# A change to a kernel

A Trainium2 kernel in raw Bass for eight cores. Each change is traced through the code before it is run; then its result is given, and at the end why.

## The inputs

From the reference program:

~~~python
D_MODEL = 1024
BATCH = 16
SEQ = 256
DEPTH = 4
DEC_BATCH = 2
DEC_SEQ = 1024
GRID_W = 64
N_MIXERS = 3
N_FOURIER_LAYERS = (DEPTH + 2) // 3
N_DELTA_LAYERS = (DEPTH + 1) // 3
N_MLSTM_LAYERS = DEPTH // 3
N_DIR = 2
EPS = 1e-6
FNET_GROUPS = 4
FNET_GROUP_DIM = D_MODEL // FNET_GROUPS
DN_HEADS = 8
DN_DK = 128
DN_DV = 128
DN_CONV = 5
DN_CHUNK = 64
DN_QKV = DN_HEADS * (2 * DN_DK + DN_DV)
DN_PROJ = DN_QKV + DN_HEADS * DN_DV + 2 * N_DIR * DN_HEADS
ML_HEADS = 8
ML_DQK = 64
ML_DV = 128
ML_CHUNK = 64
ML_HQ = ML_HEADS * ML_DQK
ML_HV = ML_HEADS * ML_DV
ML_PROJ = 2 * ML_HQ + 2 * ML_HV + 2 * N_DIR * ML_HEADS
D_FF = 2816
def setup_inputs(seed: int = 0) -> dict:
    key = jax.random.key(seed)
    ks = jax.random.split(key, 32)
    f32 = jnp.float32
    def nrm(k, shape, s):
        return jax.random.normal(k, shape, f32) * s
    D = D_MODEL
    dt = jnp.exp(jax.random.uniform(ks[22], (N_DELTA_LAYERS, N_DIR, DN_HEADS), f32, np.log(1e-3), np.log(1e-1)))
    return {
        'x_prompt': nrm(ks[0], (BATCH, SEQ, D), 1.0),
        'x_sample': nrm(ks[1], (DEC_BATCH, DEC_SEQ, D), 1.0),
        'state_delta': nrm(ks[2], (DEC_BATCH, N_DELTA_LAYERS, N_DIR, DN_HEADS, DN_DK, DN_DV), 0.1),
        'state_mlstm_c': nrm(ks[3], (DEC_BATCH, N_MLSTM_LAYERS, N_DIR, ML_HEADS, ML_DQK, ML_DV), 0.5),
        'state_mlstm_n': nrm(ks[4], (DEC_BATCH, N_MLSTM_LAYERS, N_DIR, ML_HEADS, ML_DQK), 0.5),
        'state_mlstm_m': nrm(ks[5], (DEC_BATCH, N_MLSTM_LAYERS, N_DIR, ML_HEADS), 1.0),
        'c': nrm(ks[6], (DEC_BATCH, D), 1.0),
        'c_ctx': nrm(ks[7], (D,), 1.0),
        'w_ada': nrm(ks[8], (DEPTH, D, 6 * D), D ** -0.5),
        'b_ada': nrm(ks[9], (DEPTH, 6 * D), 0.02),
        'norm_mix': 1.0 + nrm(ks[10], (DEPTH, D), 0.02),
        'norm_ffn': 1.0 + nrm(ks[11], (DEPTH, D), 0.02),
        'norm_final': 1.0 + nrm(ks[12], (D,), 0.02),
        'ffn_w_up': nrm(ks[13], (DEPTH, D, 2 * D_FF), D ** -0.5),
        'ffn_conv_w': nrm(ks[14], (DEPTH, 3, 3, D_FF), 1.0 / 3.0),
        'ffn_conv_b': nrm(ks[15], (DEPTH, D_FF), 0.02),
        'ffn_w_down': nrm(ks[16], (DEPTH, D_FF, D), D_FF ** -0.5),
        'fnet_w': nrm(ks[17], (N_FOURIER_LAYERS, D, D), D ** -0.5),
        'fnet_b': nrm(ks[18], (N_FOURIER_LAYERS, D), 0.02),
        'dn_w_in': nrm(ks[19], (N_DELTA_LAYERS, D, DN_PROJ), D ** -0.5),
        'dn_conv_w': nrm(ks[20], (N_DELTA_LAYERS, DN_CONV, DN_QKV), DN_CONV ** -0.5),
        'dn_a_log': jnp.log(jax.random.uniform(ks[21], (N_DELTA_LAYERS, N_DIR, DN_HEADS), f32, 1.0, 16.0)),
        'dn_dt_bias': jnp.log(jnp.expm1(dt)),
        'dn_norm': 1.0 + nrm(ks[23], (N_DELTA_LAYERS, DN_DV), 0.02),
        'dn_w_out': nrm(ks[24], (N_DELTA_LAYERS, DN_HEADS * DN_DV, D), (DN_HEADS * DN_DV) ** -0.5),
        'ml_w_in': nrm(ks[25], (N_MLSTM_LAYERS, D, ML_PROJ), D ** -0.5),
        'ml_b_i': nrm(ks[26], (N_MLSTM_LAYERS, N_DIR, ML_HEADS), 0.1),
        'ml_b_f': jax.random.uniform(ks[27], (N_MLSTM_LAYERS, N_DIR, ML_HEADS), f32, 3.0, 6.0),
        'ml_norm': 1.0 + nrm(ks[28], (N_MLSTM_LAYERS, ML_DV), 0.02),
        'ml_w_out': nrm(ks[29], (N_MLSTM_LAYERS, ML_HV, D), ML_HV ** -0.5),
    }
~~~

## The kernel

This version passes the check below. Parts that the changes do not touch are left out, as marked.

~~~python
import numpy as np
from contextlib import ExitStack
import concourse.bass as bass
import concourse.mybir as mybir
from concourse.bass_utils import run_bass_kernel_spmd
F32 = mybir.dt.float32
BF16 = mybir.dt.bfloat16
AF = mybir.ActivationFunctionType
ALU = mybir.AluOpType
AX = mybir.AxisListType
D = 1024
NT = 1024
# ... lines 13 to 35 left out
    def at(self, *key):
        return self.sem, self.counts.get(key, 1)
# ... lines 38 to 46 left out
class Banks:
# ... lines 48 to 51 left out
    def take(self, role, pool, signal, *key):
        i = self.turn.get(role, 0)
        self.turn[role] = i + 1
        return self.hold(pool[i % len(pool)], signal, *key)
    def hold(self, b, signal, *key):
        old = self.freed[b]
# ... lines 58 to 65 left out
    st = [("ada", l, q) for q in range(12)]
    return st[:4] + [("adafin", l, 0)] + st[4:10] + [("adafin", l, 1)] + st[10:]
def _fnet_steps(l, extra):
    st = [("fnet1", l), ("fnet2s", l, 0), ("fnet2s", l, 1)] + extra[0:1]
# ... lines 70 to 85 left out
    at = {8 + oc: [(0, oc)] for oc in range(8)}
    at.update({16: [(1, 0)], 17: [(1, 1)], 18: [(1, 2)], 19: [(1, 3)], 20: [(1, 4), (1, 5)], 21: [(1, 6), (1, 7)]})
    st = []
# ... lines 89 to 125 left out
    if st[0] in ("ada", "fnet2s", "gdnD", "mlD", "ffnup", "ffndown"):
# ... lines 127 to 130 left out
    for st in SCHEDULE:
        if st[0] in ("gdnI", "mlI"):
# ... lines 133 to 156 left out
    at = {st: i for i, st in enumerate(SCHEDULE)}
    slot, old, after = [], [], []
# ... lines 159 to 186 left out
G_HALF = [(0, 0), (1, 0), (0, 1), (1, 1)]
G_SIZES = (2, 4, 8, 16, 32, 64)
NLV = len(G_SIZES)
def _b_steps():
    st = [("bc", 0), ("bc", 1), ("mk", 0), ("bc", 2), ("mk", 1), ("bc", 3), ("mk", 2), ("mk", 3)]
    st += [("kq", p) for p in range(4)] + [("w0", 0), ("w0", 1), ("tr", 0), ("tr", 1)]
    for lv in range(NLV):
        st += [("Y", lv, d, hf) for d in range(2) for hf in range(2)]
        for d in range(2):
            st += [("dT", lv, d)] * (lv < NLV - 1) + [("dW", lv, d)]
# ... lines 197 to 304 left out
        self.scr = sb("scr", [128, self.scr_words])
# ... lines 306 to 512 left out
def x_written(S, l, sub, tt, fc):
    if sub == 1:
        if l % 3 == 0:
            return S("x").at("fnet", l, fc, tt)
        return S("x").at("gdn", 1, fc, tt) if l % 3 == 1 else S("x").at("ml", 1, fc, tt)
# ... lines 518 to 524 left out
def pe_program(pe, M, S):
    B = Banks(M.home)
# ... lines 527 to 536 left out
        for i, (tt, oc) in enumerate(N_SEQ):
# ... lines 538 to 543 left out
        for tt, fc in N_SEQ:
            norm_sum(l, sub, 6, tt, fc)
    def ada(l, q):
# ... lines 547 to 551 left out
        b, old = B.take("n", [6, 7], "mod", l, q)
# ... lines 553 to 559 left out
    def fnet1(l):
        n = 0
        pe.wait_ge(*S("ld_fb").at(l))
        for ti in range(NTI):
            if ti % 4 == 0:
                pe.wait_ge(*S("h").at(l, 0, ti // 4, 7))
            for g in range(4):
                b, old = B.take("x", ALL, "fnet1_act" if n % 2 else "fnet1_dve", l, n)
# ... lines 568 to 573 left out
    def fnet2s(l, q):
# ... lines 575 to 580 left out
        for cc in range(8):
            g, hf = cc // 2, cc % 2
            b, old = B.take("x", ALL, "fnet_f", l, q, cc)
# ... lines 584 to 586 left out
            for tk in range(8):
                for part in range(2):
                    mm = pe.matmul(ps[b][:, 0:256], M.t_AB[:, tk, g, part * 256 + hf * 128:part * 256 + (hf + 1) * 128],
# ... lines 590 to 592 left out
    def fnetw(l):
# ... lines 594 to 600 left out
        def out(oc, tt):
            t0, t1 = TILES[tt]
            b, old = B.take("x", ALL[:6], "x", "fnet", l, oc, tt)
# ... lines 604 to 614 left out
        for old in olds:
            pe.wait_ge(*S(old[0]).at(*old[1]))
        for tt, (t0, t1) in enumerate(TILES):
# ... lines 618 to 626 left out
        for tt, (t0, t1) in enumerate(TILES):
# ... lines 628 to 641 left out
        pe.wait_ge(*S("ffn_gp").at(l, c, "pad"))
        b, olds = B.hold_pair(2, "ffn_tap", l, c, 0)
        for old in olds:
            pe.wait_ge(*S(old[0]).at(*old[1]))
        for tt in range(2):
            for i, (dr, dc) in enumerate(taps):
                mm = pe.matmul(ps[b + tt][:].rearrange("p (r c) -> p r c", r=8), dg[:, i, :],
                               gp[:, 8 * tt + dr:8 * tt + dr + 8, dc:dc + 64], start=(i == 0), stop=(i == len(taps) - 1))
        mm.then_inc(*S("ffn_c_ps").inc(l, c))
    def ffnend(l):
        ffn_value(l, NCH - 1)
    def ffn_down_weights(l, g, oc):
        n = 4 if g == FFN_LAST else 2
        slot, ready = slot_of(M, S, ("ffndown", l, g, oc - oc % n))
        c0, G = FFN_GROUPS[g]
        pe.wait_ge(*ready)
        if oc == 0:
            pe.wait_ge(*S("ffn_p").at(l, c0 + G - 1))
        wv = slot[:, 0:n * G * 128].rearrange("p (q g n) -> p q g n", q=n // 2, g=G)
        return wv[:, oc % n // 2, :, (oc % 2) * 128:(oc % 2 + 1) * 128]
    def ffndown(l, g, oc):
        c0, G = FFN_GROUPS[g]
        wv = ffn_down_weights(l, g, oc)
        b, olds = B.hold_pair(6, "x", "ffn", l, g, oc)
        for old in olds:
            pe.wait_ge(*S(old[0]).at(*old[1]))
        for tt, (t0, t1) in enumerate(TILES):
            for j in range(G):
                mm = pe.matmul(ps[b + tt][:], wv[:, j, :], M.f_P[:, c0 + j, t0:t1], start=(j == 0), stop=(j == G - 1))
        mm.then_inc(*S("ffn_d_ps").inc(l, g, oc, 1))
    def ffntail(l):
        c0, G = FFN_GROUPS[FFN_LAST]
        def out(oc, tt):
            t0, t1 = TILES[tt]
            wv = ffn_down_weights(l, FFN_LAST, oc)
            b, old = B.take("d", [6, 7, 0, 1, 2, 3], "x", "ffn", l, FFN_LAST, oc, tt)
            if old:
                pe.wait_ge(*S(old[0]).at(*old[1]))
            for j in range(G):
                mm = pe.matmul(ps[b][:], wv[:, j, :], M.f_P[:, c0 + j, t0:t1], start=(j == 0), stop=(j == G - 1))
            mm.then_inc(*S("ffn_d_ps").inc(l, FFN_LAST, oc, tt))
        tail(l + 1, 0, 4, out)
    def g_gates(l):
        slot, ready = slot_of(M, S, ("gdnG", l))
        wg = wv8(slot, 192)
        pe.wait_ge(*ready)
        for tt in range(2):
            pe.wait_ge(*S("h").at(l, 0, tt, 7))
        for tt, (t0, t1) in enumerate(TILES):
            for k, lo, hi in ((0, 0, 128), (1, 128, 192)):
                _, old = B.hold(2 + 2 * tt + k, "g_gr", tt)
                if old:
                    pe.wait_ge(*S(old[0]).at(*old[1]))
                for kc in range(8):
                    mm = pe.matmul(ps[2 + 2 * tt + k][0:hi - lo, :], wg[:, kc, lo:hi], M.H[:, kc, t0:t1],
                                   start=(kc == 0), stop=(kc == 7))
            mm.then_inc(*S("g_gate_ps").inc(tt) if tt == 0 else S("g_gate_ps").inc())
        yield
        yield
        pe.wait_ge(*S("g_rl").at())
        for k, rows in ((0, M.r_gc), (1, M.r_Tb)):
            _, old = B.hold(2 + k, "g_col", k)
            pe.wait_ge(*S(old[0]).at(*old[1]))
            for ti in range(NTI):
                mm = pe.transpose(ps[2 + k][:, ti * 64:(ti + 1) * 64], rows[0:64, ti * 128:(ti + 1) * 128], M.consts[0:64, 0:64])
        mm.then_inc(*S("g_col_ps").inc())
        yield
        pe.wait_ge(*S("g_col").at(1))
        B.hold(4, "g_gl")
        for d in range(2):
            mm = pe.matmul(ps[4][:, d * 64:(d + 1) * 64].rearrange("p (t h) -> p t h", t=8), M.lastsel[:, d, :],
                           M.r_COLg[:, :, d * 32:d * 32 + 8])
        mm.then_inc(*S("g_gl_ps").inc())
        yield
    def g_A(l, h):
        slot, ready = slot_of(M, S, ("gdnA", l, h))
        wv = wv8(slot, 512)
        pe.wait_ge(*ready)
        if h == 0:
            for tt in range(2):
# ... lines 722 to 728 stand in the diff
                mm = pe.matmul(ps[b][:], wv[:, kc, j * 128:(j + 1) * 128], M.H[:, kc, t0:t1], start=(kc == 0), stop=(kc == 7))
            mm.then_inc(*S("g_proj_ps").inc(h, j, tt))
            yield
# ... lines 732 to 738 stand in the diff
                mm = pe.matmul(ps[b][:].rearrange("p (s t) -> p s t", s=2), M.g_DG[:, j * 5 + tap, :],
# ... lines 740 to 746 stand in the diff
            for ti in range(NTI):
# ... lines 748 to 760 stand in the diff
        mm.then_inc(*S("g_vt_ps").inc(h))
        yield
    def g_B(h):
        q, k, T, Y, W, NL = M.g_q[h % 2], M.g_k[h % 3], M.g_T, M.g_Y, M.g_W[h % 2], M.g_NL
        tile = lambda t, ti: t[:, ti * 128:(ti + 1) * 128]
        for st in B_STEPS:
            if st[0] == "bc":
                d, hf = G_HALF[st[1]]
                t0, t1 = TILES[hf]
# ... lines 770 to 782 stand in the diff
                for i in range(4):
# ... lines 784 to 790 stand in the diff
                    for m, rhs in enumerate((q, k) if h % 2 == 0 else (k, q)):
                        mm = pe.matmul(ps[b][:, (i * 2 + m) * 128:(i * 2 + m + 1) * 128], tile(k, ti), tile(rhs, ti))
# ... lines 793 to 799 stand in the diff
                    mm = pe.transpose(ps[b][:].bitcast(BF16)[:, ti * 128:(ti + 1) * 128], W[d][:, ti, :], M.ident)
# ... lines 801 to 807 stand in the diff
                for i in range(4):
                    mm = pe.matmul(ps[b][:, i * 128:(i + 1) * 128], NL[d][:, 4 * hf + i, :], T[d][:, 4 * hf + i, :])
                mm.then_inc(*S("g_y_ps").inc(h, lv, d, hf))
# ... lines 811 to 817 stand in the diff
                    pe.wait_ge(*S("g_dw").at(h, lv - 1, d))
                half = d if st[0] == "dT" else 1 - d
                for ti in range(NTI):
                    lhsT, rhs = (W[d], Y[d]) if st[0] == "dT" else (Y[d], W[d])
                    rv = rhs[:, ti, :].rearrange("p (g two s) -> p g two s", two=2, s=sz)[:, :, half, :]
                    mm = pe.matmul(ps[b][:, ti * 64:(ti + 1) * 64].rearrange("p (g s) -> p g s", s=sz), lhsT[:, ti, :], rv)
                mm.then_inc(*(S("g_dt_ps") if st[0] == "dT" else S("g_dw_ps")).inc(h, lv, d))
            yield
    def g_C(h):
        W, QD, KD = M.g_W[h % 2], M.g_QD[h % 2], M.g_KD[h % 2]
        qs = 0 if h % 2 == 0 else 2
        _, old = B.hold(5, "g_og", h)
        pe.wait_ge(*S(old[0]).at(*old[1]))
        for b in (6, 7):
            _, old = B.hold(b, "g_on", h)
            pe.wait_ge(*S(old[0]).at(*old[1]))
        t, o = ps[5], [ps[6], ps[7]]
        for d in range(2):
            pe.wait_ge(*S("g_dw").at(h, NLV - 1, d))
        pe.wait_ge(*S("g_kd").at(h, 1))
        for i in range(NTI):
            tis = (i, NTI - 1 - i)
            pe.wait_ge(*S("g_sb").at(h, i - 1))
            for d, ti in enumerate(tis):
                mm = pe.matmul(t[:, d * 128:(d + 1) * 128], M.g_k[h % 3][:, ti * 128:(ti + 1) * 128], M.g_Sb[:, d, :])
            mm.then_inc(*S("g_a_ps").inc(h, i))
            for d, ti in enumerate(tis):
                pe.matmul(o[ti // 4][:, (ti % 4) * 128:(ti % 4 + 1) * 128], QD[d][:, ti, :], M.g_Sb[:, d, :],
                          start=(i == 0), stop=False)
            yield
            pe.wait_ge(*S("g_rp").at(h, i))
            for d, ti in enumerate(tis):
                mm = pe.matmul(t[:, 256 + d * 128:256 + (d + 1) * 128], W[d][:, ti, :], M.g_RP[:, d, :])
            mm.then_inc(*S("g_v_ps").inc(h, i))
            yield
            pe.wait_ge(*S("g_vn").at(h, i))
            for d, ti in enumerate(tis):
                mm = pe.matmul(t[:, d * 128:(d + 1) * 128], KD[d][:, ti, :], M.g_VN[:, d, :])
            mm.then_inc(*S("g_e_ps").inc(h, i))
            for d, ti in enumerate(tis):
                mm = pe.matmul(o[ti // 4][:, (ti % 4) * 128:(ti % 4 + 1) * 128], M.g_NQ[d][:, qs, ti, :], M.g_VN[:, d, :],
                               start=False, stop=(i == NTI - 1))
            mm.then_inc(*S("g_o_ps").inc(h, i))
            yield
        yield
        yield
        pe.wait_ge(*S("g_on").at(h))
        for ti in range(NTI):
            mm = pe.transpose(t[:].bitcast(BF16)[:, ti * 128:(ti + 1) * 128], M.g_ON[:, ti, :], M.ident)
        mm.then_inc(*S("g_ot_ps").inc(h))
        yield
        yield
    def g_D(l, g):
        slot, ready = slot_of(M, S, ("gdnD", l, g))
        pe.wait_ge(*ready)
# ... lines 873 to 879 stand in the diff
                    mm = pe.matmul(ps[b][:], slot[:, c0:c0 + 128], M.g_OG[k][:, t0:t1], start=(k == 0), stop=(k == 3))
                mm.then_inc(*S("g_out_ps").inc(g, oc, tt))
                yield
    def gdnI(l, it):
        if it == 0:
            pe.wait_ge(*S("ld_pool").at())
            pe.wait_ge(*S("ld_sp").at())
        weave(gdn_stages(l, it, g_gates, g_A, g_B, g_C, g_D))
    def gdnD(l, g):
        slot, ready = slot_of(M, S, ("gdnD", l, g))
        pe.wait_ge(*ready)
        pe.wait_ge(*S("g_og").at(4 * g + 3))
        def out(oc, tt):
            t0, t1 = TILES[tt]
            b, old = B.take("gA", [0, 1, 2, 3], "x", "gdn", g, oc, tt)
            pe.wait_ge(*S(old[0]).at(*old[1]))
            for k in range(4):
                c0 = k * 1024 + oc * 128
                mm = pe.matmul(ps[b][:], slot[:, c0:c0 + 128], M.g_OG[k][:, t0:t1], start=(k == 0), stop=(k == 3))
            mm.then_inc(*S("g_out_ps").inc(g, oc, tt))
        tail(l, 1, 6, out)
    def m_gates(l):
        slot, ready = slot_of(M, S, ("mlG", l))
        wg = wv8(slot, 256)
        pe.wait_ge(*ready)
        for g in range(2):
            b, olds = B.hold_pair(2 + 2 * g, "m_gate_act", "x", g)
            for old in olds:
                pe.wait_ge(*S(old[0]).at(*old[1]))
            for tt, (t0, t1) in enumerate(TILES):
                pe.wait_ge(*S("h").at(l, 0, tt, 7))
                for kc in range(8):
                    mm = pe.matmul(ps[b + tt][:], wg[:, kc, g * 128:(g + 1) * 128], M.H[:, kc, t0:t1], start=(kc == 0), stop=(kc == 7))
        mm.then_inc(*S("m_gate_ps").inc("rows"))
        yield
        pe.wait_ge(*S("m_gate_dve").at("rows"))
        _, old = B.hold(6, "m_gate_dve", "col")
        if old:
            pe.wait_ge(*S(old[0]).at(*old[1]))
        for ti in range(NTI):
            for n, row in enumerate((M.mr_c, M.mr_m, M.mr_a, M.mr_g)):
                c0 = ti * 64 + n * 16
                mm = pe.matmul(ps[6][:, c0:c0 + 16], row[:, ti * 128:(ti + 1) * 128], M.msel[:, 16:32])
        mm.then_inc(*S("m_gate_ps").inc("col"))
        yield
        pe.wait_ge(*S("m_gate_dve").at("col"))
        _, old = B.hold(7, "m_gate_dve", "cols")
        if old:
            pe.wait_ge(*S(old[0]).at(*old[1]))
        for d in range(2):
            mm = pe.matmul(ps[7][:, d * 128:(d + 1) * 128].rearrange("p (t n h) -> p t n h", t=8, n=2), M.lastsel[:, d, :],
                           M.m_COL[:, :, 2:4, d * 8:(d + 1) * 8])
        mm.then_inc(*S("m_gate_ps").inc("last"))
        yield
    def m_A(l, h):
        slot, ready = slot_of(M, S, ("mlA", l, h))
        wv = wv8(slot, 448)
        pe.wait_ge(*ready)
        if h == 0:
            for tt in range(2):
                pe.wait_ge(*S("h").at(l, 0, tt, 7))
        cols = dict(q=(0, 128), k=(128, 192), v=(192, 320), o=(320, 448))
        for st in MA_STEPS:
            if st[0] in cols:
                (lo, hi), tt = cols[st[0]], st[1]
                t0, t1 = TILES[tt]
                b, old = B.take("mA", [0, 1], "m_evac_dve" if st[0] == "v" else "m_evac", st[0], h, tt)
                if old:
                    pe.wait_ge(*S(old[0]).at(*old[1]))
                for kc in range(8):
                    mm = pe.matmul(ps[b][0:hi - lo, :], wv[:, kc, lo:hi], M.H[:, kc, t0:t1], start=(kc == 0), stop=(kc == 7))
                mm.then_inc(*S("m_proj_ps").inc(st[0], h, tt))
            elif st[0] == "vt":
                b, old = B.take("mA", [0, 1], "m_evac", "vt", h)
                pe.wait_ge(*S(old[0]).at(*old[1]))
                pe.wait_ge(*S("m_evac_dve").at("v", h, 1))
                for ti in range(NTI):
                    mm = pe.transpose(ps[b][:].bitcast(BF16)[:, ti * 128:(ti + 1) * 128], M.m_VT[:, ti * 128:(ti + 1) * 128], M.ident)
                mm.then_inc(*S("m_proj_ps").inc("vt", h))
            else:
                b, old = B.take("mA", [0, 1], "m_evac_dve", "kt", h)
# ... lines 961 to 967 left out
    def m_B(h):
        q, k, V, KW = M.m_q[h % 2], M.m_k[h % 2], M.m_V[h % 3], M.m_KW[h % 2]
        tile = lambda t, ti: t[0:64, ti * 128:(ti + 1) * 128]
        for st in MB_STEPS:
            if st[0] == "g":
                t0, t1 = TILES[st[1]]
                b, old = B.take("mB", [2, 3, 4], "m_dec", "er", h, st[1])
# ... lines 975 to 980 left out
            elif st[0] == "mk":
                d, hf = G_HALF[st[1]]
                t0, t1 = TILES[hf]
                b, old = B.take("mB", [2, 3, 4], "m_dec", "e", h, st[1])
# ... lines 985 to 990 left out
            elif st[0] == "kq":
                hf = st[1]
                b, old = B.take("mB", [2, 3, 4], "m_score", "s", h, hf, 1)
                pe.wait_ge(*S(old[0]).at(*old[1]))
                pe.wait_ge(*S("m_evac").at("k", h, 1))
                for i in range(4):
                    ti = 4 * hf + i
                    mm = pe.matmul(ps[b][:, i * 128:(i + 1) * 128], tile(k, ti), tile(q, ti))
                mm.then_inc(*S("m_dec_ps").inc("kq", h, hf))
            else:
                b, old = B.take("mB", [2, 3, 4], "m_state", "c", h, M_U[st[1]][-1])
# ... lines 1002 to 1009 left out
    def m_C(h):
# ... lines 1011 to 1013 left out
        for st in MC_STEPS:
            if st[0] == "n":
                ti = st[1]
                b, old = B.take("mC", [5, 6, 7], "m_hb", h, ti)
# ... lines 1018 to 1022 left out
            elif st[0] == "ot":
                b, old = B.take("mC", [5, 6, 7], "m_hb", h, "og")
# ... lines 1025 to 1030 left out
    def m_D_out(l, g):
# ... lines 1032 to 1034 left out
        def out(oc, tt):
            t0, t1 = TILES[tt]
            b, old = B.take("mA", [0, 1] if g == 0 else [0, 1, 2, 3], "x", "ml", g, oc, tt)
# ... lines 1038 to 1045 left out
        for oc in range(8):
# ... lines 1047 to 1056 left out
    for st in SCHEDULE:
        if st[0] in stages:
            stages[st[0]](*st[1:])
def act_program(act, M, S):
# ... lines 1061 to 1085 left out
        for i, (tt, fc) in enumerate(N_SEQ):
# ... lines 1087 to 1106 left out
            act.wait_ge(*S("fnet2s_ps").at(l, q, cc))
            act.copy(M.t_F[:, cc, q * 256:(q + 1) * 256], M.freed_by("fnet_f", l, q, cc)[:, 0:256]).then_inc(*S("fnet_f").inc(l, q, cc))
    def ffn_silu(l, c):
        act.wait_ge(*S("ffn_tap").at(l, c, "end"))
        act.activation(M.f_ACC[c % 3], M.f_ACC[c % 3], AF.Silu, bias=M.cbT[:, l * NCH + c:l * NCH + c + 1]).then_inc(*S("ffn_sb").inc(l, c))
    def ffnup(l, c):
        gp = M.f_GP[c % 3]
        if (l, c) == (0, 0):
            act.wait_ge(*S("ld_sp").at())
            act.wait_ge(*S("ld_pool").at())
        if c == 0:
            act.wait_ge(*S("ffn_zero").at(l))
        if c >= 3:
            act.wait_ge(*S("ffn_tap").at(l, c - 3, "end"))
        if c >= 4:
            act.wait_ge(*S("ffn_c_ps").at(l, c - 4))
        for i, (dr, dc) in enumerate(ffn_pe_taps(c)):
            w = (l * NCH + c) * 9 + dr * 3 + dc
            dg = act.activation(M.f_DG[c % 4][:, i, :], M.ident, AF.Copy, scale=M.cwT[:, w:w + 1])
        dg.then_inc(*S("ffn_dg").inc(l, c))
        for tt in range(2):
            act.wait_ge(*S("ffn_g_ps").at(l, c, tt))
            act.copy(gp[:, 1 + 8 * tt:9 + 8 * tt, 1:65],
                     M.freed_by("ffn_gp", l, c, tt)[:].rearrange("p (r c) -> p r c", r=8)).then_inc(*S("ffn_gp").inc(l, c, tt))
        rows = gp[:, 1:17, :].rearrange("p (s r) c -> p s r c", s=4)
        act.wait_ge(*S("ffn_gp").at(l, c, 1))
        act.activation(rows[:, :, 1:4, 0:1], rows[:, :, 0:3, 64:65], AF.Copy, scale=M.keep[:, 1:2])
        act.activation(rows[:, :, 0:3, 65:66], rows[:, :, 1:4, 1:2], AF.Copy, scale=M.keep[:, 1:2]).then_inc(*S("ffn_gp").inc(l, c, "pad"))
        if c > 0:
            ffn_silu(l, c - 1)
    def ffnend(l):
        ffn_silu(l, NCH - 1)
    def ffntail(l):
        norm(l + 1, 0)
    def fnetw(l):
        norm(l, 1)
    def g_gates(l):
        act.activation(M.g_nea, M.gpar[:, 1:2], AF.Exp).then_inc(*S("g_gate_act").inc("nea"))
        for tt, (t0, t1) in enumerate(TILES):
            act.wait_ge(*S("g_gate_ps").at(*((0,) if tt == 0 else ())))
            pa, pb = ps[2 + 2 * tt], ps[3 + 2 * tt]
            act.activation(M.r_Ta[:, t0:t1], pa[:], AF.Abs, bias=M.gpar[:, 0:1])
            act.activation(M.r_Ra[:, t0:t1], pa[:], AF.Relu, bias=M.gpar[:, 0:1])
            act.activation(M.r_Tb[0:64, t0:t1], pb[0:64, :], AF.Abs)
            act.activation(M.r_Rb[0:64, t0:t1], pb[0:64, :], AF.Relu, scale=-1.0).then_inc(*S("g_gr").inc(tt))
        act.wait_ge(*S("g_gr").at(1))
        act.activation(M.r_Ta, M.r_Ta, AF.Exp, scale=-1.0)
        act.activation(M.r_Tb[0:64, :], M.r_Tb[0:64, :], AF.Exp, scale=-1.0).then_inc(*S("g_gate_act").inc("te"))
        act.wait_ge(*S("g_gate_act").at("te"))
        act.activation(M.r_Ta, M.r_Ta, AF.Ln, bias=M.one_col)
        act.activation(M.r_Tb[0:64, :], M.r_Tb[0:64, :], AF.Ln, bias=M.one_col[0:64, :]).then_inc(*S("g_gate_act").inc("tl"))
        yield
        yield
        yield
        act.wait_ge(*S("g_col").at(1))
        for d in range(2):
            act.activation(M.g_NEGC[:, :, d, :], M.r_COLg[:, :, d * 32:d * 32 + 8], AF.Exp)
        act.wait_ge(*S("g_gl").at())
        for d in range(2):
            eg = act.activation(M.g_EGL[:, :, d, :], ps[4][:, d * 64:(d + 1) * 64].rearrange("p (t h) -> p t h", t=8), AF.Exp)
        eg.then_inc(*S("g_egl").inc())
        yield
    def g_A(l, h):
        if h == 0:
            act.wait_ge(*S("g_cpz").at())
        else:
            act.wait_ge(*S("g_conv_ps").at(h - 1, 2, 1))
        for n, (j, tt) in enumerate(G_PROJ):
            t0, t1 = TILES[tt]
            for m in range(2 * n, min(2 * n + 2, 15)):
                w = (m // 5) * 40 + h * 5 + m % 5
                dg = act.activation(M.g_DG[:, m, :], M.ident, AF.Copy, scale=M.dcwT[:, w:w + 1])
            if n == 7:
                dg.then_inc(*S("g_dg").inc(h))
            act.wait_ge(*S("g_proj_ps").at(h, j, tt))
            if j == 3:
                act.activation(M.g_TH[tt], M.freed_by("g_z", h, tt)[:], AF.Tanh, scale=0.5).then_inc(*S("g_zt").inc(h, tt))
            else:
                act.copy(M.g_CP[:, j, 2 * tt:2 * tt + 2, 2:258],
                         M.freed_by("g_cp", h, j, tt)[:].rearrange("p (s t) -> p s t", s=2)).then_inc(*S("g_cp").inc(h, j, tt))
            yield
        for j, tt in G_CONV:
            act.wait_ge(*S("g_conv_ps").at(h, j, tt))
            act.activation(M.g_TH[tt], M.freed_by("g_qkv", h, j, tt)[:], AF.Tanh, scale=0.5).then_inc(*S("g_ct").inc(h, j, tt))
            yield
        act.wait_ge(*S("g_qkv").at(h, 2, 1))
        act.activation(M.g_SQ[0], M.g_k[h % 3], AF.Square)
        act.activation(M.g_SQ[1], M.g_q[h % 2], AF.Square).then_inc(*S("g_sq").inc(h))
        act.wait_ge(*S("g_ssq_ps").at(h))
        p = M.freed_by("g_qe", h)
        act.activation(M.g_LNKs[h % 2], p[:, 0:8], AF.Ln, bias=M.eps_col[:, 2:3])
        act.activation(M.g_LNV, p[:, 0:8], AF.Ln, bias=M.eps_col[:, 0:1], scale=0.25).then_inc(*S("g_lnv").inc(h))
        act.wait_ge(*S("g_lnv").at(h))
        act.activation(M.g_SKV, M.g_LNV, AF.Exp, scale=0.5).then_inc(*S("g_skv").inc(h))
        yield
        act.wait_ge(*S("g_kt_ps").at(h))
        act.copy(M.g_KT[h % 2].rearrange("p t c -> p (t c)"), M.freed_by("g_kt", h)[:].bitcast(BF16)).then_inc(*S("g_kt").inc(h))
        yield
        yield
    def g_B(h):
        for st in B_STEPS:
            if st[0] == "bc":
                d, hf = G_HALF[st[1]]
                t0, t1 = TILES[hf]
                if st[1] == 0:
                    act.wait_ge(*S("g_kde").at(h))
                    act.activation(M.g_KDF, M.g_KDE, AF.Exp).then_inc(*S("g_kdf").inc(h))
                act.wait_ge(*S("g_bc_ps").at(h, st[1]))
                act.activation(M.g_ER[d][:, t0:t1], M.freed_by("g_er", h, st[1])[:], AF.Exp).then_inc(*S("g_er").inc(h, st[1]))
            elif st[0] == "mk":
                d, hf = G_HALF[st[1]]
                p = M.freed_by("g_e", h, st[1])
                act.wait_ge(*S("g_mk_ps").at(h, st[1]))
                for i in range(4):
                    ti = 4 * hf + i
                    e = act.activation(M.g_E[d][:, ti, :], p[:, i * 128:(i + 1) * 128], AF.Exp, bias=M.g_BH[:, ti, d:d + 1])
                e.then_inc(*S("g_e").inc(h, st[1]))
            elif st[0] == "tr":
                d = st[1]
                act.wait_ge(*S("g_tr_ps").at(h, d))
                act.copy(M.g_T[d].rearrange("p t c -> p (t c)"), M.freed_by("g_t", h, d)[:].bitcast(BF16)).then_inc(*S("g_t").inc(h, d))
            elif st[0] == "Y":
                lv, d, hf = st[1:]
                act.wait_ge(*S("g_y_ps").at(h, lv, d, hf))
                act.copy(M.g_Y[d][:, 4 * hf:4 * hf + 4, :].rearrange("p t c -> p (t c)"),
                         M.freed_by("g_y", h, lv, d, hf)[:]).then_inc(*S("g_y").inc(h, lv, d, hf))
            yield
    def g_C(h):
        t = ps[5]
        two = lambda v: v.rearrange("p d c -> p (d c)")
        act.wait_ge(*S("g_sd").at(h))
        act.copy(two(M.g_Sb), two(M.g_SFI)).then_inc(*S("g_sb").inc(h, -1))
        for i in range(NTI):
            yield
            act.wait_ge(*S("g_v_ps").at(h, i))
            act.copy(two(M.g_VN), t[:, 256:512]).then_inc(*S("g_vn").inc(h, i))
            yield
            if i < NTI - 1:
                act.wait_ge(*S("g_sf").at(h, i))
                sf = two(M.g_SFA[(i // 2) % 2])
                if i % 2 == 1:
                    act.activation(two(M.g_Sb), sf, AF.Identity, scale=M.keep[:, 0:1]).then_inc(*S("g_sb").inc(h, i))
                else:
                    act.copy(two(M.g_Sb), sf).then_inc(*S("g_sb").inc(h, i))
            yield
        act.wait_ge(*S("g_o_ps").at(h, NTI - 1))
        for ti in range(NTI):
            act.wait_ge(*S("g_jk").at(h, ti - 1) if ti else S("g_o_ps").at(h, NTI - 1))
            act.activation(M.g_JK, ps[6 + ti // 4][:, (ti % 4) * 128:(ti % 4 + 1) * 128], AF.Square,
                           accum_out=M.g_SSQ[:, ti:ti + 1]).then_inc(*S("g_jk").inc(h, ti))
        yield
        act.wait_ge(*S("recip").at("tq", h))
        act.activation(M.g_TQ, M.g_TQ, AF.Ln).then_inc(*S("g_rinv").inc("lq", h))
        act.wait_ge(*S("g_rinv").at("lq", h))
        act.activation(M.g_RI, M.g_TQ, AF.Exp, scale=-0.5).then_inc(*S("g_rinv").inc("ri", h))
        yield
        yield
        yield
    def g_D(l, g):
        for _ in range(ND):
            yield
    def gdnI(l, it):
        weave(gdn_stages(l, it, g_gates, g_A, g_B, g_C, g_D))
    def gdnD(l, g):
        norm(l, 1)
    def m_gates(l):
# ... lines 1273 to 1293 left out
        for st in MA_STEPS:
# ... lines 1295 to 1315 left out
    def m_B(h):
        C, CB = M.m_C[h % 2], M.m_CB[h % 2]
        for st in MB_STEPS:
# ... lines 1319 to 1324 left out
            elif st[0] == "mk":
                d, hf = G_HALF[st[1]]
                p = M.freed_by("m_dec", "e", h, st[1])
                act.wait_ge(*S("m_dec_ps").at("mk", h, st[1]))
                if h > 0:
                    act.wait_ge(*S("m_score").at("s", h - 1, hf, d))
                for i in range(4):
                    ti = 4 * hf + i
# ... lines 1333 to 1360 left out
        for st in MC_STEPS:
# ... lines 1362 to 1389 left out
    for st in SCHEDULE:
        if st[0] in stages:
            stages[st[0]](*st[1:])
def dve_program(dve, M, S):
# ... lines 1394 to 1411 left out
        for i, (tt, oc) in enumerate(N_SEQ):
# ... lines 1413 to 1420 left out
        for tt, fc in N_SEQ:
# ... lines 1422 to 1480 left out
    def g_gates(l):
# ... lines 1482 to 1525 left out
        dve.wait_ge(*S("g_egl").at())
# ... lines 1527 to 1532 left out
    def g_A(l, h):
        def halo(j):
            dve.wait_ge(*S("g_cp").at(h, j, 1))
# ... lines 1536 to 1538 left out
        for n, (j, tt) in enumerate(G_PROJ):
# ... lines 1540 to 1542 left out
            if j == 3:
                dve.wait_ge(*S("g_zt").at(h, tt))
                dve.scalar_tensor_tensor(M.g_Z[h % 3][:, t0:t1], M.g_TH[tt], 1.0, M.freed_by("g_z", h, tt)[:],
                                         ALU.add, ALU.mult).then_inc(*S("g_z").inc(h, tt))
            yield
        for j, tt in G_CONV:
# ... lines 1549 to 1551 left out
            dve.scalar_tensor_tensor(dst[:, t0:t1], M.g_TH[tt], 1.0, M.freed_by("g_qkv", h, j, tt)[:],
                                     ALU.add, ALU.mult).then_inc(*S("g_qkv").inc(h, j, tt))
            yield
        dve.wait_ge(*S("g_skv").at(h))
        dve.tensor_scalar(M.g_QE[h % 3], M.freed_by("g_qe", h)[:, 8:16], 128.0 * EPS, 512.0 * EPS * EPS, ALU.mult,
                          ALU.add).then_inc(*S("g_qe").inc(h))
# ... lines 1558 to 1560 left out
        dve.tensor_tensor(M.g_V[h % 3], M.freed_by("g_vs", h)[:].bitcast(BF16).rearrange("p (t c) -> p t c", t=8),
                          M.g_SKV.unsqueeze(2).broadcast_to([128, 8, 128]), ALU.mult).then_inc(*S("g_vs").inc(h))
        yield
    def g_B(h):
        KD, KT, NQ = M.g_KD[h % 2], M.g_KT[h % 2], M.g_NQ
        def level(lv, d):
            return dve.tensor_tensor(NL[d], NQ[d][:, 1, :, :], M.lmask[:, lv, :].unsqueeze(1).broadcast_to([128, 8, 128]), ALU.mult)
# ... lines 1568 to 1571 left out
        for st in B_STEPS:
            if st == ("bc", 0):
                if h == 0:
                    dve.wait_ge(*S("g_cols").at())
                dve.wait_ge(*S("g_qe").at(h))
# ... lines 1577 to 1585 left out
            elif st[0] == "mk":
                d, hf = G_HALF[st[1]]
                t0, t1 = TILES[hf]
                dve.wait_ge(*S("g_er").at(h, st[1]))
                dve.tensor_tensor(flat(QD[d])[:, t0:t1], q[:, t0:t1], ER[d][:, t0:t1], ALU.mult).then_inc(*S("g_qd").inc(h, st[1]))
            elif st[0] == "kq":
                p = st[1]
                dve.wait_ge(*S("g_kq_ps").at(h, p))
                for d in range(2):
                    dve.wait_ge(*S("g_e").at(h, d + 2 * (p // 2)))
                    out = M.g_NQ[d][:, m0:m0 + 2, 2 * p:2 * p + 2, :].rearrange("p m t c -> p t m c")
                    dve.tensor_tensor(out, M.freed_by("g_nq", h, p, 1)[:].rearrange("p (t m c) -> p t m c", t=2, m=2),
                                      E[d][:, 2 * p:2 * p + 2, :].unsqueeze(2).broadcast_to([128, 2, 2, 128]),
                                      ALU.mult).then_inc(*S("g_nq").inc(h, p, d))
                for d in range(2 * (p == 3)):
                    dve.wait_ge(*S("g_nq").at(h, 3, d))
# ... lines 1602 to 1610 left out
            elif st[0] in ("dT", "dW"):
                lv, d = st[1:]
                sz = G_SIZES[lv]
                which, ps_sig, done = (T, "g_dt_ps", "g_dt") if st[0] == "dT" else (W, "g_dw_ps", "g_dw")
                half = d if st[0] == "dT" else 1 - d
                if st[0] == "dW" and lv < NLV - 1:
                    dve.wait_ge(*S("g_y_ps").at(h, lv, d, 1))
                    level(lv + 2, d).then_inc(*S("g_nl").inc(h, lv + 1, d))
                dve.wait_ge(*S(ps_sig).at(h, lv, d))
                v = flat(which[d]).rearrange("p (g two s) -> p g two s", two=2, s=sz)[:, :, half, :]
                dve.tensor_tensor(v, v, M.freed_by(done, h, lv, d)[:].rearrange("p (g s) -> p g s", s=sz),
                                  ALU.subtract).then_inc(*S(done).inc(h, lv, d))
            yield
    def g_C(h):
# ... lines 1625 to 1649 left out
        for hf in range(2):
            on = dve.tensor_tensor(M.g_ON[:, 4 * hf:4 * hf + 4, :], ps[6 + hf][:].rearrange("p (t c) -> p t c", t=4),
                                   M.g_RI[:, 4 * hf:4 * hf + 4].unsqueeze(2).broadcast_to([128, 4, 128]), ALU.mult)
# ... lines 1653 to 1659 left out
    def g_D(l, g):
        if g == 0:
            dve.wait_ge(*S("mod").at(l, 5))
        for oc in range(8):
            for tt in range(2):
                dve.wait_ge(*S("g_out_ps").at(g, oc, tt))
                x_update(M.freed_by("x", "gdn", g, oc, tt), M.mod(l, 2), oc, tt).then_inc(*S("x").inc("gdn", g, oc, tt))
# ... lines 1667 to 1669 left out
    def gdnD(l, g):
        def update(oc, tt):
            dve.wait_ge(*S("g_out_ps").at(g, oc, tt))
            x_update(M.freed_by("x", "gdn", g, oc, tt), M.mod(l, 2), oc, tt).then_inc(*S("x").inc("gdn", g, oc, tt))
# ... lines 1674 to 1759 left out
        for st in MA_STEPS:
# ... lines 1761 to 1773 left out
    def m_B(h):
        q, QB, KW, E, Sc, C = M.m_q[h % 2], M.m_QB[h % 2], M.m_KW[h % 2], M.m_E, M.m_S[h % 2], M.m_C[h % 2]
        for st in MB_STEPS:
# ... lines 1777 to 1788 left out
            elif st[0] == "kq":
                hf = st[1]
                dve.wait_ge(*S("m_dec_ps").at("kq", h, hf))
                for d in range(2):
                    dve.wait_ge(*S("m_dec").at("e", h, d + 2 * hf))
                    v = lambda t: t[d][:, 4 * hf:4 * hf + 4, :]
                    dve.tensor_tensor(v(Sc), M.freed_by("m_score", "s", h, hf, 1)[:].rearrange("p (t c) -> p t c", t=4), v(E),
                                      ALU.mult).then_inc(*S("m_score").inc("s", h, hf, d))
# ... lines 1797 to 1816 left out
        for st in MC_STEPS:
# ... lines 1818 to 1848 left out
        update = m_D_update(l, g)
        for oc in range(8):
# ... lines 1851 to 1864 left out
    for st in SCHEDULE:
        if st[0] in stages:
# ... lines 1867 to 1898 left out
        st = LOADS[k]
# ... lines 1900 to 1925 left out
    for n, st in enumerate(SCHEDULE):
# ... lines 1927 to 1929 left out
        if st[0] in stages:
# ... lines 1931 to 1960 left out
        for n, (tt, fc) in enumerate(N_SEQ):
# ... lines 1962 to 1974 left out
    for tt, (t0, t1) in enumerate(TILES):
# ... lines 1976 to 1983 left out
    for st in SCHEDULE:
        if st[0] in stages:
            stages[st[0]](*st[1:])
def emit(nc, es, tables):
    S = Signals(nc, es, tables)
# ... lines 1989 to 2159 left out
~~~

## The check

Each version is built for the chip and then run in the instruction-level simulator with its race detector on. The run must end, and the outputs must be finite and agree with the reference within bounds. A version can fail by a data race, a semaphore race, a deadlock, NaN or inf, wrong values, a read of memory that it has not written, or a refusal by the build. The simulator fills memory that was never written with NaN and refuses most reads of bytes that still belong to an earlier tile. The race detector takes semaphore waits and drains, with what follows from them, as order. Queue order serves between TensorE's matmuls and transposes, except in the row-tile case below; on another engine it does not order a compute instruction's write after an earlier compute instruction's read, whatever the distance. It also counts as data races, when nothing orders them, two engines on one PSUM bank and 32-partition quadrant, reads included; two matmuls from different row tiles of one tiling mode into one bank and quadrant; and two Pool instructions in which different Q7 cores both read or both write the same 16 partitions, the cores being counted from each operand's start partition. A wait on an engine's compute instruction covers its earlier compute instructions. Most reads of SBUF or PSUM bytes last written under another tensor's name are refused, padding included.

## Change 1, to the kernel above

~~~diff
--- before.py
+++ after.py
@@ -722,7 +722,7 @@
                 pe.wait_ge(*S("h").at(l, 0, tt, 7))
         for j, tt in G_PROJ:
             t0, t1 = TILES[tt]
-            b, old = B.take("gA", [0, 1], *(("g_z", h, tt) if j == 3 else ("g_cp", h, j, tt)))
+            b, old = B.take("gA", [0, 1, 2], *(("g_z", h, tt) if j == 3 else ("g_cp", h, j, tt)))
             if old:
                 pe.wait_ge(*S(old[0]).at(*old[1]))
             for kc in range(8):
@@ -732,7 +732,7 @@
         pe.wait_ge(*S("g_dg").at(h))
         for j, tt in G_CONV:
             pe.wait_ge(*S("g_halo").at(h, j))
-            b, old = B.take("gA", [0, 1], "g_qkv", h, j, tt)
+            b, old = B.take("gA", [0, 1, 2], "g_qkv", h, j, tt)
             if old:
                 pe.wait_ge(*S(old[0]).at(*old[1]))
             for tap in range(5):
@@ -740,7 +740,7 @@
                                M.g_CP[:, j, 2 * tt:2 * tt + 2, tap:tap + 256], start=(tap == 0), stop=(tap == 4))
             mm.then_inc(*S("g_conv_ps").inc(h, j, tt))
             yield
-        b, old = B.take("gA", [0, 1], "g_qe", h)
+        b, old = B.take("gA", [0, 1, 2], "g_qe", h)
         pe.wait_ge(*S(old[0]).at(*old[1]))
         pe.wait_ge(*S("g_sq").at(h))
         for i in range(2):
@@ -748,13 +748,13 @@
                 mm = pe.matmul(ps[b][:, i * 8 + ti:i * 8 + ti + 1], M.g_SQ[i][:, ti * 128:(ti + 1) * 128], M.ones_bf[:, 0:1])
         mm.then_inc(*S("g_ssq_ps").inc(h))
         yield
-        b, old = B.take("gA", [0, 1], "g_kt", h)
+        b, old = B.take("gA", [0, 1, 2], "g_kt", h)
         pe.wait_ge(*S(old[0]).at(*old[1]))
         for ti in range(NTI):
             mm = pe.transpose(ps[b][:].bitcast(BF16)[:, ti * 128:(ti + 1) * 128], M.g_k[h % 3][:, ti * 128:(ti + 1) * 128], M.ident)
         mm.then_inc(*S("g_kt_ps").inc(h))
         yield
-        b, old = B.take("gA", [0, 1], "g_vs", h)
+        b, old = B.take("gA", [0, 1, 2], "g_vs", h)
         pe.wait_ge(*S(old[0]).at(*old[1]))
         for ti in range(NTI):
             mm = pe.transpose(ps[b][:].bitcast(BF16)[:, ti * 128:(ti + 1) * 128], M.g_VT[:, ti * 128:(ti + 1) * 128], M.ident)
@@ -770,13 +770,13 @@
                 if h == 0 and st[1] == 0:
                     pe.wait_ge(*S("g_sel").at())
                     pe.wait_ge(*S("g_rl").at())
-                b, old = B.take("gB", [2, 3, 4], "g_er", h, st[1])
+                b, old = B.take("gB", [3, 4], "g_er", h, st[1])
                 pe.wait_ge(*S(old[0]).at(*old[1]))
                 pe.matmul(ps[b][:], M.g_SEL[:, d * 8 + h, :], M.g_R3[:, t0:t1]).then_inc(*S("g_bc_ps").inc(h, st[1]))
             elif st[0] == "mk":
                 d, hf = G_HALF[st[1]]
                 t0, t1 = TILES[hf]
-                b, old = B.take("gB", [2, 3, 4], "g_e", h, st[1])
+                b, old = B.take("gB", [3, 4], "g_e", h, st[1])
                 pe.wait_ge(*S(old[0]).at(*old[1]))
                 pe.matmul(ps[b][:], M.g_SEL[:, d * 8 + h, :], M.g_R3[:, t0:t1], start=True, stop=False)
                 pe.matmul(ps[b][:], M.g_SEL[0:64, d * 8 + h, :], M.g_RL[0:64, t0:t1], start=False, stop=False)
@@ -784,7 +784,7 @@
                     mm = pe.matmul(ps[b][:, i * 128:(i + 1) * 128], M.ident, M.nmask[:, d, :], start=False, stop=(i == 3))
                 mm.then_inc(*S("g_mk_ps").inc(h, st[1]))
             elif st[0] == "kq":
-                b, old = B.take("gB", [2, 3, 4], "g_nq", h, st[1], 1)
+                b, old = B.take("gB", [3, 4], "g_nq", h, st[1], 1)
                 pe.wait_ge(*S(old[0]).at(*old[1]))
                 for i in range(2):
                     ti = 2 * st[1] + i
@@ -793,7 +793,7 @@
                 mm.then_inc(*S("g_kq_ps").inc(h, st[1]))
             elif st[0] == "tr":
                 d = st[1]
-                b, old = B.take("gB", [2, 3, 4], "g_t", h, d)
+                b, old = B.take("gB", [3, 4], "g_t", h, d)
                 pe.wait_ge(*S(old[0]).at(*old[1]))
                 pe.wait_ge(*S("g_w0").at(h, d))
                 for ti in range(NTI):
@@ -801,7 +801,7 @@
                 mm.then_inc(*S("g_tr_ps").inc(h, d))
             elif st[0] == "Y":
                 lv, d, hf = st[1:]
-                b, old = B.take("gB", [2, 3, 4], "g_y", h, lv, d, hf)
+                b, old = B.take("gB", [3, 4], "g_y", h, lv, d, hf)
                 pe.wait_ge(*S(old[0]).at(*old[1]))
                 pe.wait_ge(*S("g_nl").at(h, lv, d))
                 pe.wait_ge(*(S("g_t").at(h, d) if lv == 0 else S("g_dt").at(h, lv - 1, d)))
@@ -811,7 +811,7 @@
             elif st[0] in ("dT", "dW"):
                 lv, d = st[1:]
                 sz = G_SIZES[lv]
-                b, old = B.take("gB", [2, 3, 4], "g_dt" if st[0] == "dT" else "g_dw", h, lv, d)
+                b, old = B.take("gB", [3, 4], "g_dt" if st[0] == "dT" else "g_dw", h, lv, d)
                 pe.wait_ge(*S(old[0]).at(*old[1]))
                 pe.wait_ge(*S("g_y").at(h, lv, d, 1))
                 if lv > 0:
@@ -873,7 +873,7 @@
         pe.wait_ge(*S("g_og").at(4 * g + 3))
         for oc in range(8):
             for tt, (t0, t1) in enumerate(TILES):
-                b, old = B.take("gA", [0, 1], "x", "gdn", g, oc, tt)
+                b, old = B.take("gA", [0, 1, 2], "x", "gdn", g, oc, tt)
                 pe.wait_ge(*S(old[0]).at(*old[1]))
                 for k in range(4):
                     c0 = k * 1024 + oc * 128
~~~

### Trace

1. The hunks in order.
 - g_A projections: the pool of role "gA" goes from `[0, 1]` to `[0, 1, 2]`; signals g_z and g_cp.
 - g_A convolutions: the same, signal g_qkv.
 - g_A sums of squares: the same, signal g_qe.
 - g_A k and v transposes: the same, signals g_kt and g_vs.
 - g_B bc and mk: role "gB" goes from `[2, 3, 4]` to `[3, 4]`; signals g_er and g_e.
 - g_B kq: the same, signal g_nq.
 - g_B tr: the same, signal g_t.
 - g_B Y: the same, signal g_y.
 - g_B dT and dW: the same, signals g_dt and g_dw.
 - g_D: role "gA" goes to `[0, 1, 2]`; signal x.
 No tile, shape or semaphore is new. Bank 2 moves from stage B to stages A and D.

2. Do the readers follow the move? `take` does `return self.hold(pool[i % len(pool)], signal, *key)`. ACT and DVE name the bank by key: `M.freed_by("g_cp", h, j, tt)`, `M.freed_by("g_z", h, tt)`, `M.freed_by("g_y", h, lv, d, hf)`, `M.freed_by(done, h, lv, d)`, `M.freed_by("g_qe", h)`, `M.freed_by("x", "gdn", g, oc, tt)`. No printed reader of the changed stages fixes bank 2. Fixed numbers stand in g_gates (`ps[2 + 2 * tt + k]`, `ps[2 + k]`, `ps[4]`) and g_C (`ps[5]`, `ps[6]`, `ps[7]`). g_C is disjoint from 0 to 4, so only g_gates meets the new pool.

3. gA by hand, if the count starts at 0 for head 0. The first trips take banks 0, 1, 2, 0. With eight projections (`if n == 7`), the first convolution is take 8, bank 2, whose former holder is take 5. Each take waits on `old`, the signal of the last holder of that bank. Is the signal the last read? For g_z, ACT reads for the tanh and increments g_zt; DVE waits g_zt, reads and increments g_z. g_qkv goes the same way through g_ct. For g_qe, ACT reads columns 0:8, then g_skv, and DVE reads 8:16 and increments g_qe. g_cp, g_kt, g_vs and x have one reader each, which increments. Every signal comes after both engines' reads, so a reused bank is free of readers.

4. gB by hand. Before, bc0, bc1, mk0 sat in 2, 3, 4; now they sit in 3, 4, 3. Take mk0 waits on g_er(h,0), which ACT gives after g_bc_ps(h,0). In the middle, for one level, Y(0,0), Y(0,1), Y(1,0), Y(1,1), dT0, dW0, dT1, dW1 alternate between the two banks; dT0 waits on the Y two takes earlier, released by ACT's copy; dT1 waits on dT0, released by DVE's subtract. At the last level only Y and dW are there, also alternating. A new head's bc0 waits on a holder of the head before, a dW or Y signal.

5. Question: can two banks make a cycle where three did not? The release of a take stands in the same step on ACT or DVE as on PE: g_er under "bc", g_e under "mk", g_nq under "kq", g_t under "tr", g_y under "Y", g_dt and g_dw in their own steps. PE waits at least one step later than that. The printed waits of a release refer to PE work of the same step or earlier: dW's added wait `g_y_ps` at (lv, d, 1) is earlier, and kq's `g_e` belongs to an mk step ahead of every kq. So a pool of two only shortens the lookahead. It costs overlap but closes no cycle within B.

6. Question: does bank 2 in g_A collide with g_gates, which can run beside g_A of head 0? Gates holds 2 and 3 under g_gr(0), 4 and 5 under g_gr(1), then after two yields holds 2 under g_col(0) and 3 under g_col(1). If gates comes first in each round of the weave, A takes bank 0 in round 1, bank 1 in round 2, and bank 2 in round 3 with `old` = g_col(0). If A comes first, its third take waits g_gr(0), and gates' `hold(2, "g_col", 0)` then waits on the g_cp or g_z of that take. Both orders are carried by `self.freed`, and both takers wait. ACT's reads of `ps[2]` are its Abs and Relu from `pa`, covered by the g_gr increment after them.

7. Is the data of gates intact? The transposes into bank 2 are read before g_col(0) is given, if that signal marks the read; those DVE lines are left out. The printed uses agree: ACT and PE read `M.r_COLg` in SBUF after `g_col` at 1 and never `ps[2]` again. PSUM accumulation bits: every A group begins with start, and the Trainium skill's PSUM page says such a matmul clears the bits of its bank in the quadrants written, then overwrites, so the gates' leftovers do not enter.

8. Question: a deadlock through the new wait of A on g_col(0)? PE blocks at A's third projection until DVE has copied bank 2. DVE gets there after its own A steps 1 and 2, which need at most g_zt or g_cp of projections already issued. A cycle would need DVE's g_col to stand behind DVE's third A step. DVE's gate lines, the weave and G_PROJ are left out. PE gives g_col_ps in its third step and wants g_col in its fourth, ACT also in its fourth, which fits a copy in DVE's third step. No printed line makes the cycle, though the exact place is unseen.

9. Bank 4: `B.hold(4, "g_gl")` takes no wait on `old`. It stood after g_gr(1), and stage A never takes 4, so nothing new stands before it. ACT reads `ps[4]` after g_gl, later than the freeing signal. The new second gB take (bc1) uses bank 4 where formerly the third (mk0) did. If B of head 0 follows A of head 0, as its inputs need, PE has by then waited on g_sq of head 0; if ACT issues that after its g_egl step, the wait covers the read, since a wait on an engine's compute instruction covers its earlier compute instructions. The read is ordered.

10. Row tiles: gates' transposes of 64 rows and A's 128-row matmuls share bank 2, but the semaphore wait of step 6 stands between them, so they are not in flight together. The mk group mixes 128 and 64 rows in one bank as it did, only under another number.

11. Stage D and after: g_D takes `[0, 1, 2]` in the same role, so its turn continues A's; `old` is never None, since g_A has used all three banks. gdnD goes on with `[0, 1, 2, 3]` and waits on whatever held each, bank 3 being last held by gB. The next user of bank 2, the FFN's `hold_pair(2, ...)`, waits on its olds. New waits go to signals that exist already with their counts.

12. Weighed: no fault follows from the printed lines. The riskiest new access is A's third projection into bank 2 beside g_gates; `pe.wait_ge(*S(old[0]).at(*old[1]))` with g_col(0) or g_gr(0) closes it. What is left is the unseen place of DVE's g_col in the weave, with a hang as the lesser chance. The forecast is a pass.

Verdict before the run: it passes the check (chance of passing: 85 in 100).

### Result

The version failed with a data race.

~~~text
RaceCondition: Single-core race (core 0)
WRITE(scr) without proper synchronization with prior op READ(scr) which is DVE instruction #335, but this WRITE is only synchronized with DVE instructions through #330.
Prior Instruction I-22760 : DVE TensorScalarPtr out=[dt.bfloat16@scr_set+18352:[[60100, 128], [1, 512]]] in=[dt.float32@scr_set+2520:[[30050, 128], [1, 512]], 1, dt.float32@ps_set:[[4096, 128], [1, 512]]] op0=AluOpType.add reverse0=False op1=AluOpType.mult reverse1=False apply_transpose=False is_tensor_scalar_addr=False is_scalar_tensor_tensor=True is_tensor_tensor_scan=False negate_second_output=False  update:S[g_z]++1
Current Instruction I-18168 : ACT Activation out=[dt.float32@scr_set+2520:[[30050, 128], [1, 512]]] in=[dt.float32@ps_set+1024:[[4096, 128], [1, 512]], 0, 0.5, 0] func=ActivationFunctionType.Tanh  update:S[g_ct]++1
~~~

## Trying a fix

The message: ACT's Tanh with update g_ct overwrites scr+2520, M.g_TH[tt], while DVE's scalar_tensor_tensor with update g_z (#335) may still be reading it; ACT is ordered only behind DVE #330. The g_z input is at ps_set+0, bank 0; the g_ct input at +1024 words of fp32, bank 2. Those fit takes 6 and 8 of head 0. With `[0, 1]`, take 8 reused take 6's bank, so PE waited for g_z and ACT inherited it through g_conv_ps. With `[0, 1, 2]` in g_A's takes, take 8 waits for take 5. Convolutions two takes apart reuse M.g_TH[tt] too and lose g_qkv's order likewise. ACT must itself wait for the buffer's last reader; this keeps three banks and holds whatever G_CONV's order. Across heads ACT already waits for g_qkv(h, 2, 1), likely the last.

~~~diff
--- before.py
+++ after.py
@@ -1186,7 +1186,10 @@
                          M.freed_by("g_cp", h, j, tt)[:].rearrange("p (s t) -> p s t", s=2)).then_inc(*S("g_cp").inc(h, j, tt))
             yield
+        last = {tt: ("g_z", h, tt) for tt in range(2)}
         for j, tt in G_CONV:
             act.wait_ge(*S("g_conv_ps").at(h, j, tt))
+            act.wait_ge(*S(last[tt][0]).at(*last[tt][1:]))
             act.activation(M.g_TH[tt], M.freed_by("g_qkv", h, j, tt)[:], AF.Tanh, scale=0.5).then_inc(*S("g_ct").inc(h, j, tt))
+            last[tt] = ("g_qkv", h, j, tt)
             yield
         act.wait_ge(*S("g_qkv").at(h, 2, 1))
~~~

Each convolution Tanh now waits for the DVE read that last used its half of M.g_TH: g_z for the first, g_qkv of the previous tensor afterwards. Both are given in earlier steps, from tanh results ACT has already issued, and PE used to wait for the same counts, so no cycle should appear. The risk is another buffer, in lines left out, that leaned on the two-bank order and that the first race hid. A pass is more likely than not. Chance of passing: 82 in 100.

The patched version failed with a data race.

~~~text
PsumBankConflict: PSUM bank conflict (core 0): PE WRITE(ps) and the earlier Activation READ(ps) both use PSUM bank 4, partitions 0-31, and nothing orders them: the earlier instruction is Activation instruction #392 and engine PE is only synchronized with Activation instructions through #388. Two engines may not access one 2048-byte PSUM bank within the same 32-partition quadrant at the same time, reads included and whether or not their bytes overlap (here partitions 0-127 on Activation and 0-127 on PE): the bank is one single-ported RAM per partition and the hardware does not arbitrate. On trn2 the NEFF runs to completion and NRT reports TRAINIUM_NC_ERROR_TYPE_PSUM_COLLISION (NRT_EXEC_COMPLETED_WITH_ERR, code 1004), a colliding read can return corrupted data and a colliding Activation or DVE write is mostly dropped; measured for every pairing of a PE write, an Activation read or write and a DVE read or write in one block, clean across quadrants and across banks. Order the two with a semaphore wait, or put them on different banks. (neuron-cc's scheduler fences such pairs, in a pass co
~~~

### A second try, on top of the first

The first fault no longer shows; another one appears, on PSUM bank 4. PE is ordered behind ACT only through #388, while ACT #392 reads the bank; the message is cut after that. Printed bank 4 holders in stage B name their last reader's signal. The exception is `B.hold(4, "g_gl")`: ACT waits for g_gl, then reads ps[4] twice for M.g_EGL and gives g_egl. The next taker waits only for g_gl. #389 to #392 would fit the two M.g_NEGC and two M.g_EGL activations, so #392 is likely the last. With `[3, 4]` that taker is bc1 instead of mk0, and gA's waits reach three takes back, so the accidental order is gone; step 9's assumption likely failed. PE must wait for g_egl before stage B's first take, which leaves g_gl's bookkeeping alone.

~~~diff
--- before.py
+++ after.py
@@ -769,4 +769,5 @@
                 t0, t1 = TILES[hf]
                 if h == 0 and st[1] == 0:
+                    pe.wait_ge(*S("g_egl").at())
                     pe.wait_ge(*S("g_sel").at())
                     pe.wait_ge(*S("g_rl").at())
~~~

The wait puts both reads of ps[4] in g_gates ahead of bc1. ACT's g_egl needs only g_col and g_gl, whose PE work precedes stage B, and DVE already waits for g_egl, so a hang is unlikely. The identification of #392 rests on elimination, because the weave and the full message are unseen. Another order that the two-bank pool supplied may also be missing, so a pass is somewhat more likely than not. Chance of passing: 60 in 100.

The patched version passed the check.

The run shows that the two waits together pass, and that the bank 4 conflict goes once PE waits for g_egl. The wait placed on bc1 alone was not tested, and nothing was run on a chip. The patch cures both faults with real semaphore order and keeps the change whole, giving up only some freedom of ACT and of PE's first bc. That #389 to #392 are the M.g_NEGC and M.g_EGL activations, and that step 9's assumption failed, are guesses at left-out lines.

## Why change 1 failed

Two orders rested on bank waits. For `M.g_TH[tt]`, the signal of the take two back came from the DVE instruction that read that same buffer, and g_conv_ps carried the order to ACT. G_PROJ and G_CONV are left out; the banks in the message fit this order. A wait three takes back lands on another holder.

For bank 4, `B.hold(4, "g_gl")` names a signal that comes before ACT's two reads of `ps[4]`; g_egl comes after them. Before the change nothing printed made the next taker wait for g_egl, so its order came from other waits of PE, and the earlier take of bank 4 and the longer distance in role "gA" likely removed it. The rule is that a holder's signal has to follow its last reader, or the next taker needs another wait that does.

The check decides both cases: semaphore waits and drains count as order, and two engines on one bank and quadrant race, reads included. The Trainium skill's architecture page says engines synchronise only through semaphores and that unsynchronised access is a real hazard. On a chip a late DVE would multiply by the wrong tanh; the Trainium skill's PSUM page says such a bank collision raises an error and can corrupt the read (not run).

The trace in hindsight. Step 3 stopped half-way. It found that the first convolution is "take 8, bank 2, whose former holder is take 5", then asked only whether the bank was free: "so a reused bank is free of readers". That is true of the stage A banks it counts, but no step visited `M.g_TH`.

The printed lines showed that the bank waits no longer order it. `M.g_TH[tt]` has two copies, written for j == 3 and in every convolution. Among three successive convolutions, two must share a copy, whatever the order of G_CONV, and a wait three takes back covers neither of the two takes before. PE also waits for g_halo, whose increments are left out; the first message shows that it did not order the pair reported.

Step 9 looked at the right place. It saw that ACT reads `ps[4]` "later than the freeing signal" and that bc1 now takes bank 4 first. It then set this aside with "If B of head 0 follows A of head 0" and on the condition that ACT issues g_sq of head 0 after its g_egl step, which rests on the left-out weave. The second run contradicts its "The read is ordered"; an explicit wait for g_egl would not have needed the condition.

Step 12's "no fault follows from the printed lines" therefore passed over both missing orders, its forecast of a pass was false, and it named the wrong access as the riskiest. Steps 2 and 4 recount correctly. In the patched version the waits for g_z and g_qkv cover every convolution, and the wait for g_egl covers stage B's first take.

To carry over. When a rotating PSUM pool changes size, list every SBUF buffer with fewer copies that the evacuating engines share, and check whether its reuse was ordered only by the bank wait at the old distance. Check too that each bank's freeing signal comes after its last reader, fixed holds included; where it does not and no other wait is sure to cover that reader, wait for the reader itself.
